# A change to a kernel

A Trainium2 kernel in raw Bass. Each change is traced through the code before it is run; then its result is given, and at the end why.

## The inputs

From the reference program:

~~~python
D_MODEL = 1024
BATCH = 1
SEQ = 256
DEPTH = 2
N_MIXERS = 4
D_FF = 2816
EPS = 1e-6
S5_GROUP = 16
S5_GROUPS = D_MODEL // S5_GROUP
S5_STATE = 64
DT_MIN = 1e-3
DT_MAX = 1e-1
CONV_W = 31
GM_CHUNK = 128
GM_E = 2 * D_MODEL
GM_HEADS = 8
HEAD_DIM = 64
AT_HEADS = D_MODEL // HEAD_DIM
PATTERNS = ((128, 1), (512, 4), (2048, 16))
N_PATTERNS = len(PATTERNS)
BLOCK = 128
NUM_BUCKETS = 32
MAX_DISTANCE = 2048
N_A_LAYERS = DEPTH // 2
N_B_LAYERS = DEPTH - N_A_LAYERS
ALPHA = (2.0 * DEPTH) ** 0.25
BETA = (8.0 * DEPTH) ** -0.25
LN_EPS = 1e-5
NEG_INF = -1e30
RET_HEADS = 4
RET_QK_DIM = D_MODEL // RET_HEADS
RET_V_DIM = 2 * D_MODEL // RET_HEADS
RET_CHUNK = 128
RET_IN = 2 * RET_HEADS * RET_QK_DIM + 2 * RET_HEADS * RET_V_DIM
NSA_HEADS = 16
NSA_GROUPS = 4
NSA_REP = NSA_HEADS // NSA_GROUPS
NSA_HEAD_DIM = D_MODEL // NSA_HEADS
N_BRANCH = 3
CMP_STRIDE = 16
CMP_LEN = 2 * CMP_STRIDE
CMP_HIDDEN = 256
SLC_BLOCK = 64
SLC_TOPK = 16
WINDOW = 512
Q_BLOCK = 128
PEER_HEADS = 8
def setup_inputs(seed=0):
    out = dict(first_inputs(seed))
    for name, value in second_inputs(seed + 1).items():
        if name != "x":
            out[name + "_2"] = value
    return out
def setup_inputs(seed=0):
    import zlib
    import numpy as np
    out = dict(_drawn_inputs(seed))
    spreads = {}
    factors = {'s5_a_re': 200.0,
     's5_b_glu': 8.0,
     'cv_b_in': 6.198,
     'cv_dw_b': 3.854,
     'cv_ln_b': 6.541,
     'cv_b_out': 4.499,
     'ada_b_2': 3.247,
     'kv_ada_b_2': 29.218,
     'cmp_pe_2': 8.0,
     'cmp_b1_2': 64.0,
     's5_a_im': 15.884,
     's5_log_dt': 15.933,
     's5_b_re': 23.762,
     's5_b_im': 24.406,
     's5_c_re': 23.658,
     's5_c_im': 24.693}
    for name, (base, spread) in spreads.items():
        noise = np.random.default_rng([zlib.crc32(name.encode()), seed]).standard_normal(out[name].shape)
        drawn = base * np.exp(spread * noise) if base else spread * noise
        out[name] = jnp.asarray(drawn.astype(out[name].dtype))
    for name, factor in factors.items():
        out[name] = (out[name] * factor).astype(out[name].dtype)
    return out
~~~

## The kernel

This version passes the check below. Parts that the changes do not touch are left out, as marked.

~~~python
from contextlib import ExitStack, contextmanager
import numpy as np
import concourse.bass as bass
from concourse import mybir
ALU = mybir.AluOpType
ACT = mybir.ActivationFunctionType
AX = mybir.AxisListType
F32 = mybir.dt.float32
F32R = mybir.dt.float32r
U32 = mybir.dt.uint32
I32 = mybir.dt.int32
P = 128
D = 1024
KC = D // P
T = 256
TT = T // P
FF = 2816
TILE = 1024
RING = 4
HALVES = 4
HALF = TILE // 2
EPS = 1e-6
LN_EPS = 1e-5
ALPHA = (2.0 * 2) ** 0.25
NEG = -1e30
GROUPS, STATE, GH = 64, 64, 16
ST = GROUPS * STATE // P
TAPS = 31
RH, RDK, RDV = 4, 256, 512
NG, NR, HD = 4, 4, 64
NH = NG * NR
CS, CL, CHID = 16, 32, 256
NCMP = T // CS - 1
# ... lines 34 to 42 stand in the diff
                  ("cv_dw_b", KC), ("cv_ln_g", KC), ("cv_ln_b", KC), ("c", KC), ("cmp_b1", 4), ("cmp_pe", 32)):
    COLS[_name] = _at
    _at += _n
NCOLS = _at
ROWS = {}
for _i, _name in enumerate(["post00", "post01", "post02", "post10", "post11", "post12", "cv_b_out"]
                           + [f"ln_{a}{l}{j}" for l in range(2) for j in range(2) for a in "gb"]):
    ROWS[_name] = _i
class Kernel:
    pass
class Ring:
    def __init__(self, k, total):
        self.k, self.total = k, total
        self.landed = [k.nc.alloc_semaphore(f"landed{j}") for j in range(RING)]
        self.hi_done = k.nc.alloc_semaphore("hi_done")
        self.lo_done = k.nc.alloc_semaphore("lo_done")
        self.used = k.nc.alloc_semaphore("used")
        self.early = k.nc.alloc_semaphore("early")
        self.issued = self.next = self.n_early = 0
    def take(self, n):
        first = self.next
# ... lines 64 to 67 left out
    def raw(self, n, half):
        return self.k.ring[:, n % RING, half * HALF:(half + 1) * HALF]
    def wait_split(self, pe, n, half, i=0):
        pe.wait_ge(self.lo_done, 2 * n + half + 1 + 2 * RING * i)
    def wait_used(self, eng, n, more=0):
        eng.wait_ge(self.used, 2 * n + 2 + 2 * more)
    def split_hi(self, act, n, i=0):
        act.wait_ge(self.landed[n % RING], 16 * (n // RING + 1) + 16 * i)
        for half in range(2):
            if not known(i) or n >= 2:
                act.wait_ge(self.used, 2 * n + half - HALVES + 1 + 2 * RING * i)
            act.activation(self.part(n, half, 0), self.raw(n, half), ACT.Copy).then_inc(self.hi_done, 1)
    def split_lo(self, v, n, i=0):
        for half in range(2):
            v.wait_ge(self.hi_done, 2 * n + half + 1 + 2 * RING * i)
            v.tensor_tensor(self.part(n, half, 1), self.raw(n, half), self.part(n, half, 0).bitcast(F32),
                            ALU.subtract).then_inc(self.lo_done, 1)
    def stream(self, sp, early=()):
# ... lines 86 to 88 left out
        end = min(self.total, self.next + RING)
        n = self.issued
        def load(n, i=0):
            if not known(i) or n >= RING:
                sp.wait_ge(self.lo_done, 2 * (n - RING) + 2 + 2 * RING * i)
            sp.dma_start(self.k.ring[:, n % RING, :], self.k.dram["wts"][n + i * RING]).then_inc(self.landed[n % RING], 16)
        while n < end and n < RING:
            load(n)
            n += 1
        turns = (end - n) // RING
        if turns > 1:
            with sp.Fori(0, turns) as i:
                for j in range(RING):
                    load(n + j, i)
            n += turns * RING
        while n < end:
            load(n)
            n += 1
        self.issued = end
# ... lines 108 to 110 left out
def stage(k, names):
    nc = k.nc
    k.stages += 1
    sems = {n: nc.alloc_semaphore(f"{n}_{k.stages}") for n in names.split()}
    with nc.Block(no_gpsimd_drain=True) as block:
        yield sems, block
    nc.clear_and_free_semaphores(list(sems.values()))
    nc.all_engine_barrier()
class Steps:
    def __init__(self, eng, sem):
        self.eng, self.sem, self.n = eng, sem, 0
# ... lines 122 to 124 left out
    def wait(self):
        self.eng.wait_ge(self.sem, self.n)
# ... lines 127 to 131 left out
def rounds(eng, n, unroll, body):
# ... lines 133 to 135 left out
    if full > 2:
        with eng.Fori(1, full) as i:
            for j in range(unroll):
                body(i * unroll + j, j, i)
        first = full * unroll
    else:
        first = unroll
# ... lines 143 to 149 left out
def to_columns(k, rms=None, mod=None):
    with stage(k, "squared rooted normed turned dve hi") as (s, block):
        @block.sync
        def _(sp):
            k.w.stream(sp)
        @block.scalar
        def _(act):
            if rms is not None:
# ... lines 158 to 162 left out
            for kp in range(4):
                act.wait_ge(s["turned"], kp + 1)
                for kc in (2 * kp, 2 * kp + 1):
                    at = (kc % 2) * T
                    scale = col(k, "norm_pre", rms * KC + kc) if rms is not None else 1.0
                    act.activation(k.hT[:, 0, kc, :], k.ps[:, 4 + kp, at:at + T], ACT.Copy, scale=scale).then_inc(s["hi"], 1)
        @block.vector
        def _(v):
            st = Steps(v, s["dve"])
            if rms is not None:
# ... lines 173 to 179 left out
            else:
                sc, sh = mod
# ... lines 182 to 184 left out
            for kc in range(KC):
                v.wait_ge(s["hi"], kc // 2 * 2 + 2)
                at = (kc % 2) * T
                scale = col(k, "norm_pre", rms * KC + kc) if rms is not None else 1.0
# ... lines 189 to 191 left out
        def _(pe):
            pe.wait_ge(s["normed"], TT)
            for kp in range(4):
                for kc in (2 * kp, 2 * kp + 1):
                    for tt in range(TT):
                        at = (kc % 2) * T + tt * P
                        last = pe.transpose(k.ps[:, 4 + kp, at:at + P], k.tmp[:, tt, kc * P:(kc + 1) * P], k.ident[:, :])
                last.then_inc(s["turned"], 1)
def rows_to_columns(k, src):
    with stage(k, "turned hi") as (s, block):
        @block.sync
        def _(sp):
            k.w.stream(sp)
        @block.tensor
        def _(pe):
            for c2 in range(KC // 2):
                for c in (2 * c2, 2 * c2 + 1):
                    for tt in range(TT):
                        at = (c % 2) * T + tt * P
                        last = pe.transpose(k.ps[:, 4 + c2, at:at + P], src[:, tt, c * P:(c + 1) * P], k.ident[:, :])
                last.then_inc(s["turned"], 1)
        two = lambda ap: ap.rearrange("p (c t) -> p c t", c=2)
        @block.scalar
        def _(act):
            for c2 in range(KC // 2):
                act.wait_ge(s["turned"], c2 + 1)
                act.activation(k.hT[:, 0, 2 * c2:2 * c2 + 2, :], two(k.ps[:, 4 + c2, :]), ACT.Copy).then_inc(s["hi"], 1)
        @block.vector
        def _(v):
            for c2 in range(KC // 2):
                v.wait_ge(s["hi"], c2 + 1)
                v.tensor_tensor(k.hT[:, 1, 2 * c2:2 * c2 + 2, :], two(k.ps[:, 4 + c2, :]),
                                k.hT[:, 0, 2 * c2:2 * c2 + 2, :].bitcast(F32), ALU.subtract)
def split_columns(k, src, n=KC):
    with stage(k, "hi") as (s, block):
        dst = [part(k, p, n, src.shape[2]) for p in range(2)]
        @block.sync
        def _(sp):
            k.w.stream(sp)
        @block.scalar
        def _(act):
            for h in range(2):
                c = slice(h * n // 2, (h + 1) * n // 2)
                act.activation(dst[0][:, c], src[:, c], ACT.Copy).then_inc(s["hi"], 1)
        @block.vector
        def _(v):
            for h in range(2):
                c = slice(h * n // 2, (h + 1) * n // 2)
                v.wait_ge(s["hi"], h + 1)
                v.tensor_tensor(dst[1][:, c], src[:, c], dst[0][:, c].bitcast(F32), ALU.subtract)
# ... lines 242 to 247 left out
def residual_rms(k, row, coef, bias_row=None):
    with stage(k, "g_in b_in squared rooted dve biased") as (s, block):
        @block.sync
        def _(sp):
            sp.dma_start(k.row[:, 0, :], k.dram["rows"][ROWS[row]]).then_inc(s["g_in"], 16)
            if bias_row:
                sp.dma_start(k.row[:, 1, :], k.dram["rows"][ROWS[bias_row]]).then_inc(s["b_in"], 16)
            k.w.stream(sp)
# ... lines 256 to 260 left out
        def _(act):
            for b in range(4):
                if bias_row:
                    act.wait_ge(s["biased"], b + 1)
                act.activation(k.ps[:, 4 + b, :], y(b), ACT.Square, scale=1.0 / 32,
                               accum_out=k.stat[:, b:b + 1]).then_inc(s["squared"], 1)
            act.wait_ge(s["dve"], 2)
            act.activation(k.stat[:, 8:10], k.stat[:, 6:8], ACT.Sqrt).then_inc(s["rooted"], 1)
# ... lines 269 to 291 left out
def residual_ln(k, gate, ln_g, ln_b, early=()):
    with stage(k, "g_in b_in rooted eps_in dve") as (s, block):
        @block.sync
        def _(sp):
            sp.dma_start(k.row[:, 0, :], k.dram["rows"][ROWS[ln_g]]).then_inc(s["g_in"], 16)
            sp.dma_start(k.row[:, 1, :], k.dram["rows"][ROWS[ln_b]]).then_inc(s["b_in"], 16)
            k.w.stream(sp, early)
        @block.scalar
        def _(act):
            act.wait_ge(s["eps_in"], 1)
            act.activation(k.stat[:, 34:36], k.stat[:, 32:34], ACT.Sqrt).then_inc(s["rooted"], 1)
# ... lines 303 to 333 left out
def splitting(k, block, first, n, after=None, act_first=None):
    @block.scalar
    def _(act):
        if act_first:
            act_first(act)
        for f in range(n):
            if after and f >= 2:
                after(act, f - 2)
            k.w.split_hi(act, first + f)
        if after:
            for f in range(max(n - 2, 0), n):
                after(act, f)
    @block.vector
    def _(v):
        def tile(f, j, i):
            k.w.split_lo(v, first + j, i)
        rounds(v, n, RING, tile)
# ... lines 351 to 364 left out
def project_columns(k, n, evacuate, early=()):
    first = k.w.take(n)
    with stage(k, "stored") as (s, block):
        @block.sync
        def _(sp):
            k.w.stream(sp, early)
        @block.tensor
        def _(pe):
            def tile(f, j, i):
                if not known(f) or f >= 4:
                    pe.wait_ge(s["stored"], f - 3)
                column_product(k, pe, first + j, k.ps[:, 4 + j % 4, 0:T], i)
            rounds(pe, n, RING, tile)
# ... lines 378 to 381 left out
def project_rows(k, groups=1, evacuate=None, start=True, stop=True):
    n = KC * groups
    first = k.w.take(n)
    with stage(k, "stored") as (s, block):
        @block.sync
        def _(sp):
            k.w.stream(sp)
        @block.tensor
        def _(pe):
            for f in range(n):
                g, kc = f // KC, f % KC
                if g >= 2 and kc == 0:
                    pe.wait_ge(s["stored"], 4 * (g - 1))
                row_product(k, pe, first + f, lambda tt, half: k.ps[:, 4 * (g % 2) + 2 * tt + half, :],
                            lambda lo, tt: k.hT[:, lo, kc, tt * P:(tt + 1) * P],
                            start and kc == 0, stop and kc == KC - 1)
# ... lines 398 to 405 left out
MOD_SEMS = "m_bias m_out m_stored"
class Modulation:
    def __init__(self, k, first_row, ng, scratch, bank, s):
        self.k, self.row, self.ng, self.s = k, first_row, ng, s
        self.first = k.w.take(KC * ng)
# ... lines 411 to 414 left out
    def load(self, sp):
        sp.dma_start(self.bias, self.k.dram["mod_bias"][self.row:self.row + self.ng, :]).then_inc(self.s["m_bias"], 16)
    def tensor(self, pe, begin=0, end=None):
        k = self.k
        for f in range(begin, self.n if end is None else end):
# ... lines 420 to 431 left out
                                lambda lo: k.w.part(self.first + f, half, lo), False, kc == KC - 1)
                last.then_inc(k.w.used, 1)
    def keep(self, act, g):
        k = self.k
        k.w.wait_used(act, self.first + (g + 1) * KC - 1)
        if g >= 1:
            act.wait_ge(self.s["m_stored"], 16 * g)
        p = slice(P - 32, P - 31)
        for half in range(2):
            act.activation(self.kept[:, half * HALF:(half + 1) * HALF], k.ps[p, self.bank + half, :],
                           ACT.Copy).then_inc(self.s["m_out"], 1)
        act.wait_ge(self.s["m_out"], 2 * (g + 1))
        act.dma_start(k.mod_rows[self.row + g:self.row + g + 1, :], self.kept).then_inc(self.s["m_stored"], 16)
    def scalar(self, act, begin=0, end=None):
        end = self.n if end is None else end
        for f in range(begin, end):
            if f >= 2 and (f - 2) % KC == KC - 1:
                self.keep(act, (f - 2) // KC)
            self.k.w.split_hi(act, self.first + f)
# ... lines 451 to 460 stand in the diff
        self.k, self.n, self.func, self.dst, self.bank, self.s = k, n, func, dst, bank, s
        self.first = k.w.take(n)
    def tensor(self, pe):
        def item(f, j, i):
            if not known(f) or f >= 2:
                pe.wait_ge(self.s["h_stored"], f - 1)
            column_product(self.k, pe, self.first + j, self.k.ps[:, self.bank + j % 2, 0:T], i)
        rounds(pe, self.n, RING, item)
    def store(self, act, f):
        self.k.w.wait_used(act, self.first + f)
        act.activation(self.dst[:, f, :], self.k.ps[:, self.bank + f % 2, 0:T], self.func).then_inc(self.s["h_stored"], 1)
    def scalar(self, act, begin, end):
        for f in range(begin, end):
            self.k.w.split_hi(act, self.first + f)
            if f >= 1:
                self.store(act, f - 1)
        if end == self.n:
            self.store(act, self.n - 1)
    def gpsimd(self, pool):
        def item(f, j, i):
            self.k.w.split_lo(pool, self.first + j, i)
        rounds(pool, self.n, RING, item)
def held_downs(k, items, src):
    first = k.w.take(items)
    with stage(k, "gated_hi gated") as (s, block):
        @block.sync
        def _(sp):
            k.w.stream(sp)
        @block.tensor
        def _(pe):
            def item(f, j, i):
                pe.wait_ge(s["gated"], f + 1)
                row_product(k, pe, first + j, lambda tt, half: k.ps[:, 2 * tt + half, :],
                            lambda lo, tt: k.gatedT[:, j % 2, lo, tt * P:(tt + 1) * P], known(f) and f == 0, False, i)
            rounds(pe, items, RING, item)
        @block.scalar
        def _(act):
            def item(f, j, i):
                k.w.split_hi(act, first + j, i)
            rounds(act, items, RING, item)
        @block.vector
        def _(v):
            def item(f, j, i):
                k.w.split_lo(v, first + j, i)
            rounds(v, items, RING, item)
# ... lines 506 to 519 left out
def gated_mlp(k, items, ups, func, factor, early=(), start=True):
    per = ups + 1
    n_tiles = per * items
    first = k.w.take(n_tiles)
    steady = first + 2 * ups
    BODY = 4
    with stage(k, "activated multiplied gated_hi gated") as (s, block):
        @block.sync
        def _(sp):
            k.w.stream(sp, early)
        def turns(i):
            return i * (BODY * per // RING)
        @block.tensor
        def _(pe):
# ... lines 534 to 548 left out
            rounds(pe, items - 2, BODY, both)
            for f in (items - 2, items - 1):
                down(f, f % 2, first + n_tiles - items + f, 0, stop=f == items - 1)
        def splits(eng, split, post):
            for n in range(2 * ups):
                split(eng, first + n, 0)
            post(0, 0)
            def one(g, j, i):
                post(g + 1, j + 1)
                for u in range(per):
                    split(eng, steady + j * per + u, turns(i))
            rounds(eng, items - 2, BODY, one)
            post(items - 1, items - 1)
            for n in range(2):
                split(eng, first + n_tiles - 2 + n, 0)
# ... lines 564 to 577 left out
        def _(v):
            def item(f, j):
                v.wait_ge(s["activated"], f + 1)
                v.tensor_tensor(k.acted[:, j % 2, :], k.acted[:, j % 2, :], factor(f, j % 4), ALU.mult).then_inc(s["multiplied"], 1)
            splits(v, k.w.split_lo, item)
        @block.gpsimd
        def _(pool):
# ... lines 585 to 593 left out
            rounds(pool, items, BODY, item)
# ... lines 595 to 598 left out
def s5(k):
    big = k.big
# ... lines 601 to 623 left out
    with stage(k, "loaded dt_exp mag_exp red sines zeroed dve " + MOD_SEMS) as (s, block):
        mod = Modulation(k, *MOD_S5, k.g2[:, :], 6, s)
        @block.sync
        def _(sp):
            for n, (dst, src) in enumerate(((par[:, A_RE, :], k.dram["s5_par"][0]), (par[:, A_IM, :], k.dram["s5_par"][1]),
                                            (par[:, DT, :], k.dram["s5_par"][2]), (b_re, k.dram["s5_bc"][0]), (b_im, k.dram["s5_bc"][1]),
                                            (c_re, k.dram["s5_bc"][2]), (c_im, k.dram["s5_bc"][3]))):
                sp.dma_start(dst, src).then_inc(s["loaded"], 16)
            mod.load(sp)
            k.w.stream(sp)
        @block.tensor
        def _(pe):
            mod.tensor(pe)
        @block.scalar
        def _(act):
            act.wait_ge(s["loaded"], 7 * 16)
            act.activation(par[:, DT, :], par[:, DT, :], ACT.Exp).then_inc(s["dt_exp"], 1)
            act.wait_ge(s["red"], 1)
            act.activation(par[:, MAG, :], par[:, MAG, :], ACT.Exp).then_inc(s["mag_exp"], 1)
            act.wait_ge(s["red"], 2)
            act.activation(par[:, SIN, :], par[:, RED, :], ACT.Sin).then_inc(s["sines"], 1)
            act.activation(par[:, SINH, :], par[:, RED, :], ACT.Sin, scale=0.5).then_inc(s["sines"], 1)
            mod.scalar(act)
        @block.gpsimd
# ... lines 648 to 654 stand in the diff
            q = lambda n: par[:, n, :]
            tt = lambda o, a, b, op: st.link(v.tensor_tensor(q(o), q(a), q(b), op))
            v.wait_ge(s["dt_exp"], 1)
            v.tensor_tensor(q(MAG), q(DT), q(A_RE), ALU.mult).then_inc(s["red"], 1)
            tt(TH, DT, A_IM, ALU.mult)
            st.link(v.tensor_scalar(q(KQ), q(TH), float(np.float32(1 / (2 * np.pi))), 12582912.0, ALU.mult, ALU.add))
            st.link(v.tensor_scalar(q(KQ), q(KQ), -12582912.0, None, ALU.add))
            c1 = 6.28125
            c2 = float(np.float32(np.floor((2 * np.pi - c1) * 2 ** 21) / 2 ** 21))
            c3 = float(np.float32(2 * np.pi - c1 - c2))
            st.link(v.scalar_tensor_tensor(q(RED), q(KQ), -c1, q(TH), ALU.mult, ALU.add))
            st.link(v.scalar_tensor_tensor(q(RED), q(KQ), -c2, q(RED), ALU.mult, ALU.add))
            st.link(v.scalar_tensor_tensor(q(RED), q(KQ), -c3, q(RED), ALU.mult, ALU.add))
            v.tensor_scalar(q(RED), q(RED), 3.1415925, -3.1415925, ALU.min, ALU.max).then_inc(s["red"], 1)
            v.wait_ge(s["sines"], 2)
            v.wait_ge(s["mag_exp"], 1)
            tt(COS, SINH, SINH, ALU.mult)
            st.link(v.tensor_scalar(q(COS), q(COS), -2.0, 1.0, ALU.mult, ALU.add))
            tt(AB_RE, MAG, COS, ALU.mult)
# ... lines 674 to 704 left out
            pc, psn = COS, SIN
            st.wait()
            for n in range(8):
                m = 1 << n
                cb, sb = (bc(q(a).unsqueeze(2), [P, ST, m]) for a in (pc, psn))
                lo, hi = slice(0, m), slice(m, 2 * m)
                pp = prod[:, :, 0:m]
                st.done(v.tensor_tensor(cosT[:, :, hi], cosT[:, :, lo], cb, ALU.mult))
                st.link(v.tensor_tensor(pp, sinT[:, :, lo], sb, ALU.mult))
                st.done(v.tensor_tensor(cosT[:, :, hi], cosT[:, :, hi], pp, ALU.subtract))
                st.done(v.tensor_tensor(sinT[:, :, hi], sinT[:, :, lo], cb, ALU.mult))
                st.wait()
                st.link(v.tensor_tensor(pp, cosT[:, :, lo], sb, ALU.mult))
                st.link(v.tensor_tensor(sinT[:, :, hi], sinT[:, :, hi], pp, ALU.add))
                if n < 7:
                    nc_, ns_ = POW + 2 * n, POW + 2 * n + 1
                    tt(T0, pc, pc, ALU.mult)
                    tt(T1, psn, psn, ALU.mult)
                    tt(nc_, T0, T1, ALU.subtract)
# ... lines 724 to 729 stand in the diff
            k.w.stream(sp)
        @block.tensor
        def _(pe):
            for n in range(2):
                for c in range(KC):
                    last = pe.transpose(k.ps[:, 2 * n + c // 4, (c % 4) * P:(c % 4 + 1) * P],
                                        bx[n][:, 4 * c:4 * c + 4, :].rearrange("p s h -> p (s h)"), k.ident[:, :])
                last.then_inc(s["turned"], 1)
        @block.vector
        def _(v):
# ... lines 740 to 750 stand in the diff
            def bu(t):
                c, j = t // 4, t % 4
                rows = slice(32 * j, 32 * j + 32)
                if t >= 2:
                    pe.wait_ge(s["bu_read"], t - 1)
                for n in range(2):
                    last = pe.matmul(k.ps[:, 4 + t % 2, n * T:(n + 1) * T], bT[n][rows, c, :], uT[rows, c, :],
                                     start=True, stop=True)
                last.then_inc(s["bu_ready"], 1)
            def y(t):
                c, j = t // 4, t % 4
                pe.wait_ge(s["back_re"], t + 1)
                pe.wait_ge(s["back_im"], t + 1)
                if j == 0 and c >= 2:
                    pe.wait_ge(s["y_read"], c - 1)
                for n in range(2):
                    last = pe.matmul(k.ps[32 * j:32 * j + 32, c % 2, 0:T], cx[n][:, t, :],
                                     st2[t % 2][:, n * T:(n + 1) * T], start=n == 0, stop=n == 1)
                last.then_inc(s["y_ready"], 1)
            bu(0)
            for t in range(ST):
                if t + 1 < ST:
# ... lines 773 to 780 stand in the diff
        def _(v):
            st = Steps(v, s["dve"])
            def sine_product(t):
                v.wait_ge(s["zed"], t + 1)
                if t >= 2:
                    v.wait_ge(s["back_re"], t - 1)
                    v.wait_ge(s["back_im"], t - 1)
                v.tensor_tensor(two(gb[t % 2]), two(z2[t % 2]), bc(sinT[:, t, :].unsqueeze(1), [P, 2, T]),
                                ALU.mult).then_inc(s["by_sin"], 1)
            for t in range(ST):
                v.wait_ge(s["bu_ready"], t + 1)
                cb, sb = (bc(x[:, t, :].unsqueeze(1), [P, 2, T]) for x in (cosT, sinT))
                bu = k.ps[:, 4 + t % 2, :]
                st.done(v.tensor_tensor(two(at), two(bu), cb, ALU.mult))
                v.tensor_tensor(two(bt), two(bu), sb, ALU.mult).then_inc(s["bu_read"], 1)
                if t >= 1:
                    sine_product(t - 1)
                v.wait_ge(s["bu_read"], t + 1)
                st.wait()
                st.done(v.tensor_tensor(zin[:, 0:T], at[:, 0:T], bt[:, T:2 * T], ALU.add))
                st.done(v.tensor_tensor(zin[:, T:2 * T], at[:, T:2 * T], bt[:, 0:T], ALU.subtract))
                st.wait()
                if t >= 2:
                    v.wait_ge(s["by_cos"], t - 1)
                    v.wait_ge(s["by_sin"], t - 1)
                mag = bc(par[:, MAG, t:t + 1], [P, T])
                for n in range(2):
                    last = v.tensor_tensor_scan(z2[t % 2][:, n * T:(n + 1) * T], mag, zin[:, n * T:(n + 1) * T], 0.0,
                                                ALU.mult, ALU.add)
                    if n == 0:
                        st.done(last)
                last.then_inc(s["zed"], 1)
            sine_product(ST - 1)
        @block.gpsimd
        def _(pool):
            for t in range(ST):
                u = t % 2
                pool.wait_ge(s["zed"], t + 1)
                if t >= 2:
                    pool.wait_ge(s["back_re"], t - 1)
                    pool.wait_ge(s["back_im"], t - 1)
                pool.tensor_tensor(two(ga[u]), two(z2[u]), bc(cosT[:, t, :].unsqueeze(1), [P, 2, T]),
                                   ALU.mult).then_inc(s["by_cos"], 1)
                pool.wait_ge(s["by_cos"], t + 1)
                pool.wait_ge(s["by_sin"], t + 1)
                if t >= 2:
# ... lines 827 to 838 stand in the diff
                act.activation(cy[:, c, :], k.ps[:, c % 2, 0:T], ACT.Copy).then_inc(s["y_read"], 1)
    with stage(k, "sum") as (s, block):
        @block.vector
        def _(v):
            v.tensor_tensor(yT, yT, cy, ALU.add).then_inc(s["sum"], 1)
        @block.scalar
        def _(act):
            act.wait_ge(s["sum"], 1)
            act.activation(yT, yT, ACT.Gelu_apprx_tanh)
    split_columns(k, yT)
    project_columns(k, KC, lambda act, f, ps: act.activation(uT[:, f, :], ps, ACT.Sigmoid, bias=col(k, "s5_b_glu", f)))
    with stage(k, "gated") as (s, block):
        @block.vector
        def _(v):
            v.tensor_tensor(yT, yT, uT, ALU.mult).then_inc(s["gated"], 1)
    split_columns(k, yT)
    project_rows(k)
    residual_rms(k, "post01", 1.0)
def conv(k):
    big = k.big
    PAD = TAPS - 1
    L = PAD + T
    a = big[:, 0:2048].rearrange("p (c t) -> p c t", c=KC)
    g = big[:, 2048:4096].rearrange("p (c t) -> p c t", c=KC)
    zp = big[:, 4096:4096 + KC * L].rearrange("p (c t) -> p c t", c=KC)
    z = big[:, 8192:10240].rearrange("p (c t) -> p c t", c=KC)
    sq = big[:, 10240:12288].rearrange("p (c t) -> p c t", c=KC)
    mean_w = big[:, 12288:12416]
    sd = big[:, 12416:12672]
    rstd = big[:, 12672:12928]
    to_columns(k, rms=4)
    both = big[:, 0:4096].rearrange("p (c t) -> p c t", c=2 * KC)
    project_columns(k, 2 * KC, lambda act, f, ps: act.activation(
        both[:, f, :], ps, ACT.Identity if f < KC else ACT.Sigmoid, bias=col(k, "cv_b_in", f)))
    with stage(k, "dve tap mean_in centred squared_ var_in rooted normed " + MOD_SEMS) as (s, block):
        mod = Modulation(k, *MOD_CONV, k.g2[:, :], 6, s)
        @block.sync
        def _(sp):
            mod.load(sp)
# ... lines 878 to 884 stand in the diff
            st.done(v.memset(mean_w, 1.0 / D))
            st.done(v.memset(zp[:, :, 0:PAD], 0.0))
            st.done(v.tensor_tensor(zp[:, :, PAD:L], a, g, ALU.mult))
            st.wait()
            for f in range(KC):
                v.tensor_scalar(z[:, f, :], zp[:, f, 0:T], col(k, "cv_dw", f), col(k, "cv_dw_b", f), ALU.mult,
                                ALU.add).then_inc(s["tap"], 1)
            with v.Fori(1, TAPS) as i:
                for f in range(KC):
                    v.wait_ge(s["tap"], i * KC + f - KC + 1)
                    v.scalar_tensor_tensor(z[:, f, :], zp[:, f, bass.ds(i, T)], col(k, "cv_dw", i * KC + f),
                                           z[:, f, :], ALU.mult, ALU.add).then_inc(s["tap"], 1)
            v.wait_ge(s["mean_in"], 1)
            mean = bc(k.ps[:, 4, 0:T].unsqueeze(1), [P, KC, T])
            v.tensor_tensor(z, z, mean, ALU.subtract).then_inc(s["centred"], 1)
            v.wait_ge(s["centred"], 1)
            v.tensor_tensor(sq, z, z, ALU.mult).then_inc(s["squared_"], 1)
            v.wait_ge(s["var_in"], 1)
            st.done(v.tensor_scalar(sd, k.ps[:, 5, 0:T], EPS, None, ALU.add))
            v.wait_ge(s["rooted"], 1)
# ... lines 905 to 907 left out
        def _(pe):
            mod.tensor(pe, 0, CMOD_MEAN)
# ... lines 910 to 913 left out
            mod.tensor(pe, CMOD_MEAN, CMOD_VAR)
# ... lines 915 to 918 left out
            mod.tensor(pe, CMOD_VAR)
        @block.scalar
        def _(act):
            mod.scalar(act, 0, CMOD_VAR)
            act.wait_ge(s["dve"], 4)
            act.activation(sd, sd, ACT.Sqrt).then_inc(s["rooted"], 1)
            mod.scalar(act, CMOD_VAR)
            act.wait_ge(s["normed"], 1)
            for f in range(KC):
                act.activation(sq[:, f, :], z[:, f, :], ACT.Silu, scale=col(k, "cv_ln_g", f), bias=col(k, "cv_ln_b", f))
# ... lines 929 to 933 left out
def retention(k):
    big = k.big
# ... lines 936 to 941 left out
    dec = view(20480, RH, 384)
    rope = view(22016, 2, T)
    half = view(22528, 8, T)
    prob = view(24576, 2, 384)
    to_columns(k, mod=(mod_row(k, 1), mod_row(k, 0)))
    project_columns(k, 16, lambda act, f, ps: act.activation(raw[:, f, :], ps, ACT.Copy))
    def store(act, g, tt, h, ps):
        cols = slice((g % 2) * 1024 + h * 512, (g % 2) * 1024 + h * 512 + 512)
        if g < 2:
            return act.activation(val[:, tt, cols], ps, ACT.Copy)
        return act.activation(gate[:, tt, cols], ps, ACT.Silu)
    project_rows(k, 4, store)
    with stage(k, "loaded dve scored decayed summed st eps_in rooted done_ scaled " + MOD_SEMS) as (s, block):
        mod = Modulation(k, *MOD_RET, k.tmp[:, 0, :], 6, s)
        @block.sync
        def _(sp):
            sp.dma_start(dec, k.dram["decay"]).then_inc(s["loaded"], 16)
            sp.dma_start(rope, k.dram["rope"]).then_inc(s["loaded"], 16)
            mod.load(sp)
# ... lines 961 to 967 stand in the diff
            v.wait_ge(s["loaded"], 32)
            x1 = raw.rearrange("p (h c) t -> p c h t", c=2)[:, 0]
            x2 = raw.rearrange("p (h c) t -> p c h t", c=2)[:, 1]
            y1 = qk.rearrange("p (h c) t -> p c h t", c=2)[:, 0]
            y2 = qk.rearrange("p (h c) t -> p c h t", c=2)[:, 1]
            cb, sb = (bc(rope[:, n, :].unsqueeze(1), [P, 8, T]) for n in range(2))
            st.done(v.tensor_tensor(y1, x1, cb, ALU.mult))
            st.link(v.tensor_tensor(half, x2, sb, ALU.mult))
            st.done(v.tensor_tensor(y1, y1, half, ALU.subtract))
            st.done(v.tensor_tensor(y2, x2, cb, ALU.mult))
            st.wait()
            st.link(v.tensor_tensor(half, x1, sb, ALU.mult))
            v.tensor_tensor(y2, y2, half, ALU.add).then_inc(s["scaled"], 1)
            for h in range(RH):
                v.wait_ge(s["scored"], h + 1)
                if h >= 2:
                    v.wait_ge(s["summed"], h - 1)
                v.tensor_tensor(prob[:, h % 2, :], k.ps[:, 4 + h % 2, 0:384], dec[:, h, :], ALU.mult).then_inc(s["decayed"], 1)
                v.wait_ge(s["summed"], h + 1)
# ... lines 987 to 1008 left out
        def _(act):
            tiles = RMOD_FIRST
            mod.scalar(act, 0, tiles)
            for h in range(RH):
                if h < RH - 1:
                    mod.scalar(act, tiles, tiles + RMOD_STEP)
# ... lines 1015 to 1017 left out
            mod.scalar(act, tiles, mod.n)
        @block.tensor
        def _(pe):
            mod.tensor(pe, 0, RMOD_FIRST)
# ... lines 1022 to 1033 left out
            for h in range(RH):
# ... lines 1035 to 1046 left out
                mod.tensor(pe, at, mod.n if h == RH - 1 else at + RMOD_STEP)
# ... lines 1048 to 1051 left out
def peer(k, layer, sc, sh):
    big = k.big
# ... lines 1054 to 1071 left out
    to_columns(k, mod=(sc, sh))
    project_columns(k, 16, lambda act, f, ps: act.activation(qT[:, f, :], ps, ACT.Copy))
    with stage(k, "keys_in scored stored dve maxed exped picked turned " + HELD_SEMS) as (s, block):
        beside = HeldUps(k, HELD, func, W[:, PK - HELD:, :], 6, s)
        @block.sync
        def _(sp):
            sp.dma_start(keys, k.dram["peer_keys"][layer]).then_inc(s["keys_in"], 16)
            k.w.stream(sp)
        @block.gpsimd
        def _(pool):
            beside.gpsimd(pool)
# ... lines 1083 to 1100 left out
        def _(act):
            for n in range(8):
                act.wait_ge(s["scored"], n + 1)
                act.activation(sc_[:, n // 4, 4 * (n % 4):4 * (n % 4) + 4, :].rearrange("p c n -> p (c n)"),
                               k.ps[:, n % 4, :], ACT.Copy).then_inc(s["stored"], 1)
            beside.scalar(act, 0, 4 * KC)
            act.wait_ge(s["maxed"], 1)
            act.activation(cv, cv, ACT.Exp).then_inc(s["exped"], 1)
            beside.scalar(act, 4 * KC, beside.n)
# ... lines 1110 to 1172 left out
    with stage(k, "first second_v second_p second_a far scattered act_stored weighted") as (s, block):
        @block.sync
        def _(sp):
            k.w.stream(sp)
        def second(eng, g, b, qs):
            for q in qs:
                t = g * 4 + q
                last = eng.tensor_scalar(one2[:, b, q, :], k.iota[:, :], pick_at(1, t), pick_at(2, t), ALU.is_equal, ALU.mult)
            return last
        @block.vector
        def _(v):
# ... lines 1184 to 1198 left out
            rounds(v, groups, 4, group)
# ... lines 1200 to 1202 left out
        def _(pool):
            def group(g, j, i):
                b = j % 2
                if not known(g) or g >= 2:
                    pool.wait_ge(s["scattered"], g - 1)
                second(pool, g, b, ON_GPSIMD).then_inc(s["second_p"], 1)
            for g in range(groups):
                group(g, g % 4, 0)
        @block.tensor
        def _(pe):
# ... lines 1213 to 1223 left out
            rounds(pe, groups, 4, group)
        @block.scalar
        def _(act):
# ... lines 1227 to 1243 left out
            rounds(act, groups, 4, group)
# ... lines 1245 to 1250 left out
def shared_kv(k, early):
    big = k.big
# ... lines 1253 to 1259 left out
    mod = lambda j: big[:, 26624 + 1024 * j:27648 + 1024 * j]
    to_columns(k, mod=(mod(1), mod(0)))
# ... lines 1262 to 1267 left out
    first = k.w.take(4)
    with stage(k, "blocked") as (s, block):
        @block.sync
        def _(sp):
            k.w.stream(sp)
        @block.tensor
        def _(pe):
            for kc in range(KC):
                n, half = first + kc // 2, kc % 2
                k.w.wait_split(pe, n, half)
                for tt in range(TT):
                    last = products(pe, k.ps[:, tt, :], lambda lo: k.hT[:, lo, kc, tt * P:(tt + 1) * P],
                                    lambda lo: k.w.part(n, half, lo), kc == 0, kc == KC - 1)
                last.then_inc(k.w.used, 1)
# ... lines 1282 to 1287 left out
    with stage(k, "blocked") as (s, block):
        @block.vector
        def _(v):
            for c in range(2):
                for m in range(16):
                    v.tensor_scalar(blk[:, c, m, :].rearrange("p (g n) -> p g n", g=NG),
                                    kvs[:, 4 * c:4 * c + 4, 2 * m:2 * m + CS * (NCMP - 1) + 1:CS],
                                    col(k, "cmp_pe", 16 * c + m), None, ALU.add).then_inc(s["blocked"], 1)
    split_columns(k, blk.rearrange("p c m n -> p (c m) n"), 32)
    first = k.w.take(8)
    NB = NG * NCMP
    with stage(k, "w2_in rows turned gelued spread zeroed multiplied kept") as (s, block):
        @block.sync
        def _(sp):
            sp.dma_start(w2k, k.dram["cmp_w2k"]).then_inc(s["w2_in"], 16)
            sp.dma_start(w2v, k.dram["cmp_w2v"]).then_inc(s["w2_in"], 16)
            k.w.stream(sp)
# ... lines 1305 to 1349 left out
        def _(v):
            v.memset(big[:, 4608:5632], 0.0).then_inc(s["zeroed"], 1)
            for f in range(8):
                k.w.split_lo(v, first + f)
# ... lines 1354 to 1363 left out
def nsa(k):
    big = k.big
# ... lines 1366 to 1378 left out
    to_columns(k, mod=(mod_row(k, 1), mod_row(k, 0)))
    project_columns(k, KC, lambda act, f, ps: act.activation(qT[:, f, :], ps, ACT.Copy, scale=float(HD) ** -0.5))
    first = k.w.take(1)
    with stage(k, "loaded") as (s, block):
        @block.sync
        def _(sp):
            sp.dma_start(mask, k.dram["mask"]).then_inc(s["loaded"], 16)
            sp.dma_start(cmask, k.dram["cmask"]).then_inc(s["loaded"], 16)
            sp.wait_ge(s["loaded"], 32)
            k.w.stream(sp)
# ... lines 1389 to 1403 left out
    for qt in range(TT):
# ... lines 1405 to 1408 left out
        with stage(k, "scored dve maxed exped picked turned kept") as (s, block):
            @block.sync
            def _(sp):
                k.w.stream(sp)
# ... lines 1413 to 1447 left out
            def _(act):
                act.wait_ge(s["maxed"], 1)
                act.activation(cs[:, :, 0:NCMP], cs[:, :, 0:NCMP], ACT.Exp).then_inc(s["exped"], 1)
        with stage(k, "scored dve minned exped weighed turned back summed stored") as (s, block):
            @block.sync
            def _(sp):
                k.w.stream(sp)
# ... lines 1455 to 1540 left out
def build(nc, dram, out, total):
    with ExitStack() as ctx:
# ... lines 1543 to 1546 left out
        k.ring = sb("ring", [P, RING, TILE])
# ... lines 1548 to 1551 left out
        k.big_t = sb("big", [P, PK * T])
        k.big = k.big_t[:, :]
        k.g2 = sb("g2", [P, D])
# ... lines 1555 to 1570 left out
        with stage(k, "in_ silu hi") as (s, block):
            @block.scalar
            def _(act):
                act.wait_ge(s["in_"], 64)
                act.activation(k.stat[:, 0:KC], k.cols[:, COLS["c"]:COLS["c"] + KC], ACT.Silu).then_inc(s["silu"], 1)
                act.wait_ge(s["silu"], 1)
                act.activation(k.c2[:, 0, :], k.stat[:, 0:KC], ACT.Copy).then_inc(s["hi"], 1)
            @block.vector
            def _(v):
                v.wait_ge(s["hi"], 1)
                v.tensor_tensor(k.c2[:, 1, :], k.stat[:, 0:KC], k.c2[:, 0, :].bitcast(F32), ALU.subtract)
            @block.sync
            def _(sp):
                sp.dma_start(k.x[:, :, :], k.dram["x_in"].rearrange("(a p) n -> p a n", p=P)).then_inc(s["in_"], 16)
                sp.dma_start(k.cols[:, :], k.dram["cols_in"]).then_inc(s["in_"], 16)
                sp.dma_start(k.ident[:, :], k.dram["ident_in"]).then_inc(s["in_"], 16)
                sp.dma_start(k.iota[:, :], k.dram["iota_in"]).then_inc(s["in_"], 16)
                k.w.stream(sp)
                sp.wait_ge(s["in_"], 64)
# ... lines 1590 to 1602 left out
        with stage(k, "out_done") as (s, block):
            @block.sync
            def _(sp):
                sp.dma_start(out.rearrange("(a p) n -> p a n", p=P), k.x[:, :, :]).then_inc(s["out_done"], 16)
                sp.wait_ge(s["out_done"], 16)
# ... lines 1608 to 1613 left out
def weave(ups, downs):
    out = [u[f] for f in range(2) for u in ups]
    for g in range(len(downs) - 2):
        out += [u[g + 2] for u in ups] + [downs[g]]
    return out + [downs[-2], downs[-1]]
def lay_out(a):
    tiles = []
    mod_tiles = np.concatenate([row_tiles(w) for w in (a["ada_w_2"][0], a["kv_ada_w_2"], a["ada_w_2"][1])])
    def mod_tiles_of(rows):
        tiles.extend(mod_tiles[rows[0] * KC:(rows[0] + rows[1]) * KC])
    def ffn_tiles(i, j):
        tiles.extend(weave([column_tiles(a["ffn_w1"][i, j]), column_tiles(a["ffn_w3"][i, j])], row_tiles(a["ffn_w2"][i, j])))
    def peer_tiles(layer):
        tiles.extend(column_tiles(a["peer_w_q_2"][layer]))
        u = a["peer_u_2"][layer].reshape(PK, PK, KC, P).transpose(0, 3, 2, 1).reshape(PK, P, TILE)
        v = a["peer_v_2"][layer].reshape(PK, PK, TILE)
        n = PK - HELD
        tiles.extend(u[n:])
        tiles.extend(v[n:])
        tiles.extend(weave([u[:n]], v[:n]))
# ... lines 1634 to 1640 stand in the diff
    ffn_tiles(1, 0)
    tiles.extend(column_tiles(a["cv_w_in"][0]))
    mod_tiles_of(MOD_CONV)
    tiles.extend(row_tiles(a["cv_w_out"][0]))
    ffn_tiles(1, 1)
    tiles.extend(column_tiles(a["ret_w_in_2"][0][:, :2048]))
    tiles.extend(row_tiles(a["ret_w_in_2"][0][:, 2048:]))
    mod_tiles_of(MOD_RET)
    tiles.extend(row_tiles(a["ret_w_o_2"][0]))
    peer_tiles(0)
    kv = a["nsa_w_kv_2"].reshape(D, 3, 2, NG, HD)
    twice = lambda w: np.concatenate([w, w], axis=2).reshape(D, -1)
    tiles.extend(column_tiles(twice(kv[:, 0].reshape(D, 2 * NG, HD))))
    tiles.extend(column_tiles(twice(kv[:, 1:, 0].reshape(D, 2 * NG, HD))))
    v = kv[:, 1:, 1].reshape(4, 2, P, 512)
    tiles.extend(v.transpose(0, 2, 1, 3).reshape(4, P, TILE))
    w1 = a["cmp_w1_2"].reshape(2, 4, 4, P, CHID)
    tiles.extend(w1.transpose(0, 1, 3, 2, 4).reshape(8, P, TILE))
    w = a["nsa_w_in_2"][0]
    tiles.extend(column_tiles(w[:, :NH * HD]))
# ... lines 1661 to 1720 left out
~~~

## The check

Each version is built for the chip and then run in the instruction-level simulator with its race detector on. The run must end, and the outputs must be finite and agree with the reference within bounds. A version can fail by a data race, a semaphore race, a deadlock, NaN or inf, wrong values, a read of memory that it has not written, or a refusal by the build. The simulator fills memory that was never written with NaN and refuses most reads of bytes that still belong to an earlier tile.

## Change 1, to the kernel above

~~~diff
--- before.py
+++ after.py
@@ -34,9 +34,10 @@
 PH, PK, PTOP = 8, 128, 16
 ON_VECTOR, ON_GPSIMD, ON_SCALAR = (0, 1), (2,), (3,)
 HELD = 40
-MOD_S5, MOD_SCAN, MOD_CONV, MOD_RET = (0, 5), (5, 1), (6, 6), (12, 2)
+MOD_S5, MOD_CONV, MOD_RET = (0, 7), (7, 5), (12, 2)
+MOD_S5_POOL = 24
 RMOD_FIRST, RMOD_STEP = 8, 2
-CMOD_MEAN, CMOD_VAR = 44, 46
+CMOD_MEAN, CMOD_VAR = 37, 38
 COLS = {}
 _at = 0
 for _name, _n in (("norm_pre", 6 * KC), ("s5_d", KC), ("s5_b_glu", KC), ("cv_b_in", 2 * KC), ("cv_dw", TAPS * KC),
@@ -451,10 +452,13 @@
         if end == self.n:
             self.keep(act, self.ng - 1)
             act.wait_ge(self.s["m_stored"], 16 * self.ng)
-    def gpsimd(self, pool):
+    def lo_parts(self, eng, begin=0, end=None):
+        end = self.n if end is None else end
+        if begin:
+            eng.wait_ge(self.k.w.lo_done, 2 * (self.first + begin))
         def tile(f, j, i):
-            self.k.w.split_lo(pool, self.first + j, i)
-        rounds(pool, self.n, RING, tile)
+            self.k.w.split_lo(eng, self.first + begin + j, i)
+        rounds(eng, end - begin, RING, tile)
 HELD_SEMS = "h_stored"
 class HeldUps:
     def __init__(self, k, n, func, dst, bank, s):
@@ -648,7 +652,7 @@
         def _(pool):
             for m in (*bx, *cx):
                 pool.memset(m, 0.0).then_inc(s["zeroed"], 1)
-            mod.gpsimd(pool)
+            mod.lo_parts(pool, 0, MOD_S5_POOL)
         @block.vector
         def _(v):
             st = Steps(v, s["dve"])
@@ -724,6 +728,7 @@
                     tt(T0, pc, psn, ALU.mult)
                     st.link(v.tensor_scalar(q(ns_), q(T0), 2.0, None, ALU.mult))
                     pc, psn = nc_, ns_
+            mod.lo_parts(v, MOD_S5_POOL)
     with stage(k, "turned bT_in") as (s, block):
         @block.sync
         def _(sp):
@@ -740,11 +745,9 @@
             for n in range(2):
                 v.wait_ge(s["turned"], n + 1)
                 v.tensor_copy(bT[n], k.ps[:, 2 * n:2 * n + 2, :].rearrange("p b (c m) -> p (b c) m", m=P))
-    with stage(k, "bu_ready bu_read dve zed by_cos by_sin back_re back_im y_ready y_read gel " + MOD_SEMS) as (s, block):
-        mod = Modulation(k, *MOD_SCAN, big[:, 27648:28672], 6, s)
-        @block.sync
-        def _(sp):
-            mod.load(sp)
+    with stage(k, "bu_ready bu_read dve zed by_cos by_sin back_re back_im y_ready y_read gel") as (s, block):
+        @block.sync
+        def _(sp):
             k.w.stream(sp)
         @block.tensor
         def _(pe):
@@ -773,8 +776,6 @@
                     bu(t + 1)
                 if t >= 1:
                     y(t - 1)
-                if t % 4 == 3:
-                    mod.tensor(pe, t // 4, t // 4 + 1)
             y(ST - 1)
         two = lambda ap: ap.rearrange("p (n t) -> p n t", n=2)
         @block.vector
@@ -827,12 +828,9 @@
                     pool.wait_ge(s["y_ready"], t - 1)
                 pool.tensor_tensor(st2[u][:, 0:T], ga[u][:, 0:T], gb[u][:, T:2 * T], ALU.subtract).then_inc(s["back_re"], 1)
                 pool.tensor_tensor(st2[u][:, T:2 * T], ga[u][:, T:2 * T], gb[u][:, 0:T], ALU.add).then_inc(s["back_im"], 1)
-                if t % 4 == 1:
-                    k.w.split_lo(pool, mod.first + t // 4)
         @block.scalar
         def _(act):
             for c in range(KC):
-                mod.scalar(act, c, c + 1)
                 act.wait_ge(s["y_ready"], 4 * c + 4)
                 act.activation(yT[:, c, :], uT[:, c, :], ACT.Copy, scale=col(k, "s5_d", c)).then_inc(s["gel"], 1)
                 act.wait_ge(s["gel"], c + 1)
@@ -878,7 +876,7 @@
             k.w.stream(sp)
         @block.gpsimd
         def _(pool):
-            mod.gpsimd(pool)
+            mod.lo_parts(pool)
         @block.vector
         def _(v):
             st = Steps(v, s["dve"])
@@ -961,7 +959,7 @@
             k.w.stream(sp)
         @block.gpsimd
         def _(pool):
-            mod.gpsimd(pool)
+            mod.lo_parts(pool)
         @block.vector
         def _(v):
             st = Steps(v, s["dve"])
@@ -1634,7 +1632,6 @@
     ffn_tiles(0, 0)
     tiles.extend(column_tiles(a["s5_w_in"][0]))
     mod_tiles_of(MOD_S5)
-    mod_tiles_of(MOD_SCAN)
     tiles.extend(column_tiles(a["s5_w_glu"][0]))
     tiles.extend(row_tiles(a["s5_w_out"][0]))
     ffn_tiles(0, 1)
~~~

### Trace

1. The diff, hunk by hunk.
 - Constants: `MOD_SCAN` goes. `MOD_S5` becomes (0, 7), `MOD_CONV` (7, 5), `MOD_S5_POOL` is 24, and `CMOD_MEAN, CMOD_VAR` become 37, 38.
 - `Modulation.gpsimd(pool)` becomes `lo_parts(eng, begin, end)`, with a wait on `lo_done` when `begin` is nonzero.
 - s5 first stage: pool splits tiles 0..23, and vector splits 24..55 after its trigonometry.
 - s5 scan stage: the modulation leaves sync, tensor, gpsimd and scalar, together with `MOD_SEMS` and the scratch `big[:, 27648:28672]`.
 - conv and retention: calls renamed.
 - `lay_out`: `mod_tiles_of(MOD_SCAN)` is removed.

2. Weight order. The old rows were 5+1 before `s5_w_glu` and 6 before `cv_w_out`; now they are 7 and 5. Both total 12, so the tile total is unchanged. The kernel takes 56 tiles at `self.first = k.w.take(KC * ng)` in s5's first stage, then the glu tiles. The layout places rows 0..6 (tiles 0..55) after `s5_w_in` and then `s5_w_glu`. In conv it is `cv_w_in`, tiles 56..95, `cv_w_out`. Retention still begins at row 12. Bias and result rows use the same `self.row`, so the three numberings agree.

3. Are rows read before they are written? The first printed reader of modulation rows after s5 and conv is retention's `mod_row(k, 1), mod_row(k, 0)`. Rows 0..11 are all stored by the end of conv, as before, and row 6 is only stored earlier.

4. Scratch for seven rows. `load` writes a bias of `ng` rows into `k.g2`, whose width is 1024, while `kept` is taken beside `p = slice(P - 32, P - 31)`. The exact slices are in omitted lines; seven rows by 1024 fit g2, far below partition 96. The omitted bias matmul cannot be inspected; conv already ran it with ng = 6.

5. Pool's share. `lo_parts(pool, 0, 24)` has begin = 0, so no extra wait, and `rounds(eng, 24, 4, tile)`. Trip 0 is tiles first+0..3, a middle trip i = 3 adds 24 to the `hi_done` wait, and the last trip i = 5 handles 20..23. Pool ends with `lo_done` = 2·(first+24).

6. Vector's share. `rounds(v, 32, 4, tile)` calls `split_lo(first + 24 + j, i)`. With i = 0 the waits are `hi_done` ≥ 2(first+24+j)+half+1. With i = 7, j = 3 the tile is first+55 and the last wait is 2(first+55)+2. Operand addresses use n modulo 4 for the raw ring. A trip moves four tiles, so these addresses repeat, the same form `splitting` uses on this engine. The subtract has two SBUF inputs and writes SBUF over the same partitions, so it is legal on VectorE.

7. Can two engines' increments of `lo_done` be confused? Vector starts with `eng.wait_ge(self.k.w.lo_done, 2 * (self.first + begin))`. That value is reached only when pool's 48 increments have landed. Thus every PE wait up to tile 23 is met by pool alone, and every later one by vector. SP's `load` waits see the same ordered count. This closes the semaphore question.

8. Overwriting of lo slots at the handover. Tile 24's lo may reuse a slot that pool wrote for tile 22 and PE read. Vector waits on `hi_done` for tile 24 half 0; ACT raised it after `used` ≥ 2(first+24)−3, which means tile 22 half 0 was consumed. Pool's own write is covered by the handover wait as well. Half 1 needs `used` ≥ 2(first+24)−2, tile 22 complete. No slot race remains.

9. Does the late vector share deadlock the stage? Vector waits on `dt_exp`, `mag_exp` and `sines`; ACT issues all of them before `mod.scalar(act)`. ACT's waits on `red` are met early in the vector program. Pool's memsets precede its splits, so a wait on `zeroed` among omitted lines could be met. While vector is in the trigonometry, ACT may stop near tile 26 on `used`, PE at tile 24 on `lo_done`, SP at tile 28. None of these is awaited by vector's printed trigonometry. Once vector reaches `lo_parts`, tile 24 frees everything in order.

10. ACT's `keep` with 7 groups: it runs at f = 9, 17, ..., 49 for g = 0..5, and g = 6 at `end == self.n`. At f = 49 it waits for tile 47, whose hi was made two tiles earlier. The lo of tile 47 comes from vector, which does not wait on `keep`. The final wait is `m_stored` ≥ 112, seven DMAs of 16, each preceded by the wait for the one before it.

11. Prefetch past the stage. `end = next + RING` loads four glu tiles; the last waits for tile first+55's lo, vector's last increment. In the scan stage `next` is unchanged, so `stream` issues nothing, and no splitting engine is needed there.

12. Waits lost in the scan.
 - PE lost only `mod.tensor`; `bu` keeps `bu_read`, and `y` keeps `back_re`, `back_im`, `y_read`.
 - Pool lost a `hi_done` wait; its `st2` writes keep `y_ready` ≥ t−1.
 - ACT lost `split_hi`, `keep` and `m_stored` waits; each c still begins with `y_ready` ≥ 4c+4, then `gel`.
 
 Those removed waits guarded ring parts, bank 6/7 and the scratch row, none of which the scan now touches. No remaining line there names `mod`.

13. conv, n = 40. PE runs 0..36, mean, 37, var, 38..39. ACT runs 0..37, then waits `dve` ≥ 4, then 38..39. Does ACT's split of 37 need PE beyond the mean? Half 1 needs 2·37−2 = 72 uses, that is, tiles 0..35: before the mean. PE's tile 37 needs that hi and pool's lo, both available. Vector's `var_in` follows tile 37, and its fourth `dve` step releases ACT. Then 38 proceeds: half 1 needs 74 uses, tiles 0..36. No cycle.

14. conv groups: `keep` at f = 9, 17, 25, 33 handles g = 0..3, and g = 4 comes at the end. Tiles 37 and 38 fall inside group 4 (32..39), just as 44 and 46 fell inside old group 5. Mean and variance are read from banks 4 and 5 while the open group accumulates from bank 6. The Trainium skill's PSUM page says a `first_mm` clears only its own bank and written quadrants, so the mean and variance matmuls leave the open sum intact.

15. Weighing. No fault follows from the printed lines. The riskiest new access is vector's takeover of lo slots and of `lo_done` at tile 24; the opening wait on `2 * (self.first + begin)` with `hi_done` closes it. The remaining doubt is the omitted modulation lines for seven bias rows. The forecast is a pass.

Verdict before the run: it passes the check (chance of passing: 90 in 100).

### Result

The version passed the check.

## Why change 1 passed

A near version failed with a data race:

~~~text
RaceCondition: Single-core race (core 0)
READ(g2) without proper synchronization with prior op WRITE(g2) which is Activation instruction #906, but this READ is only synchronized with Activation instructions through #903. The current op is SDMA packets on HWDGE queue of Activation (qActDynamicHW) engines 0 (#12 on engine 0).
Prior Instruction I-10065 : ACT Activation wait:S[m_stored_25]>=64 out=[dt.float32@g2_set+98304:[[1024, 1], [1, 512]]] in=[dt.float32@ps_set+396288:[[4096, 1], [1, 512]], 0, 1, 0] func=ActivationFunctionType.Copy  update:S[m_out_25]++1
[cut]
~~~

From that version to this one:

~~~diff
--- before.py
+++ after.py
@@ -38,5 +38,5 @@
 MOD_S5_POOL = 24
 RMOD_FIRST, RMOD_STEP = 8, 2
-CMOD_MEAN, CMOD_VAR = 38, 40
+CMOD_MEAN, CMOD_VAR = 37, 38
 COLS = {}
 _at = 0
~~~

The fragile place is conv's split of the modulation on ScalarE: `mod.scalar(act, 0, CMOD_VAR)` then `mod.scalar(act, CMOD_VAR)`. `scalar` ends with `if end == self.n:` followed by `self.keep(act, self.ng - 1)`. With 5 groups, n = 40. `CMOD_VAR` = 38 keeps the first call short of n, so the last `keep` runs once.

With 40 in the near version both calls have `end` = 40, and the second has no tiles, so `keep(act, 4)` runs twice. The first run brings `m_out` to 10 and waits for `m_stored` 80. In the second run `act.wait_ge(self.s["m_out"], 2 * (g + 1))` asks for 10, already met, so the DMA may read `kept` before the two new Copies (11 and 12) land.

The message fits: the blamed ACT write waits for `m_stored_25` >= 64 = 16·4, so g = 4. It writes g2 at 98304 = 96·1024, the first half of `kept` on partition 96, from bank 6, and the unordered reader is a DMA on the Activation queue. Both runs of `keep(act, 4)` carry that wait; the counts make the second the likely writer.

The rule is the code's count: each wait on `m_out` assumes one `keep` per group.

On a chip. No chip run of this version is shown, and a pass in the simulator leaves that open.

The trace in hindsight. The forecast was right. Steps 13 and 14 come closest: ACT runs 0..37, then 38..39, and g = 4 is kept at the end. Neither asks whether `end == self.n` could be true in both calls, which is the near version's fault, and step 15 names the takeover at tile 24 as the riskiest access instead. The passing version does not have the double `keep`, since 38 is not 40. The pass settles, for the checker, the handover of `lo_done` and the doubt in steps 4 and 15 about seven bias rows, which rested on left-out lines.

To carry over. When a change resizes work that is issued in several ranges, check each boundary constant against the new total: if an earlier range reaches the end and a later one is empty, an end-of-work action guarded by `end == self.n` runs twice, and its counted wait is already met.
